# A change to a kernel

A Trainium2 kernel in Tile. Each change is traced through the code before it is run; then its result is given, and at the end why.

## The inputs

From the reference program:

~~~python
D_MODEL = 2048
BATCH = 1
SEQ = 128
DEPTH = 2
DEC_BATCH = 1
DEC_SEQ = 256
PAST_LEN = 128
GRID_W = 64
EPS = 1e-6
HEAD_DIM = 128
A_HEADS = D_MODEL // 256
A_KV_HEADS = A_HEADS // 4
A_WIDTH = A_HEADS * HEAD_DIM
KV_WIDTH = A_KV_HEADS * HEAD_DIM
Q_BLOCK = 128
ROPE_THETA = 10000.0
ATTN_SCALE = HEAD_DIM ** -0.5
CHUNK = 128
B_GROUPS = 4
B_WIDTH = D_MODEL // 4
B_GC = B_WIDTH // B_GROUPS
POOL_WINDOWS = (2, 4, 8, 16)
C_GROUPS = 4
C_WIDTH = D_MODEL // 4
C_GC = C_WIDTH // C_GROUPS
N_BRANCH = 3
IN_SPLITS = (A_WIDTH, KV_WIDTH, KV_WIDTH, A_WIDTH, B_WIDTH, B_WIDTH, B_WIDTH, C_WIDTH, C_WIDTH)
IN_COLS = 2 * A_WIDTH + 2 * KV_WIDTH + 3 * B_WIDTH + 2 * C_WIDTH
kernel_name = "hybrid_ctx_prefix_gqa_sgu_pool_step"
_drawn_inputs = setup_inputs
def setup_inputs(seed: int = 0) -> dict:
    key = jax.random.key(seed)
    ks = jax.random.split(key, 32)
    nrm = jax.random.normal
    f32 = jnp.float32
    d = D_MODEL
    return {
        "x_prompt": nrm(ks[0], (BATCH, SEQ, d), f32),
        "x_sample": nrm(ks[1], (DEC_BATCH, DEC_SEQ, d), f32),
        "cache_k": nrm(ks[2], (DEC_BATCH, DEPTH, PAST_LEN, A_KV_HEADS, HEAD_DIM), f32),
        "cache_v": nrm(ks[3], (DEC_BATCH, DEPTH, PAST_LEN, A_KV_HEADS, HEAD_DIM), f32),
        "c": nrm(ks[4], (DEC_BATCH, d), f32),
        "c_ctx": nrm(ks[5], (d,), f32),
        "norm_w": 1.0 + 0.02 * nrm(ks[6], (DEPTH, d), f32),
        "w_ada": 0.5 * d ** -0.5 * nrm(ks[7], (DEPTH, d, 3 * d), f32),
        "b_ada": 0.01 * nrm(ks[8], (DEPTH, 3 * d), f32),
        "w_in": d ** -0.5 * nrm(ks[9], (DEPTH, d, IN_COLS), f32),
        "q_norm_w": 1.0 + 0.02 * nrm(ks[10], (DEPTH, HEAD_DIM), f32),
        "k_norm_w": 1.0 + 0.02 * nrm(ks[11], (DEPTH, HEAD_DIM), f32),
        "sgu_norm_w": 1.0 + 0.02 * nrm(ks[12], (DEPTH, B_WIDTH), f32),
        "w_sgu": CHUNK ** -0.5 * nrm(ks[13], (DEPTH, B_GROUPS, CHUNK, CHUNK), f32),
        "b_sgu": 0.02 * nrm(ks[14], (DEPTH, B_GROUPS, CHUNK), f32),
        "w_pool": C_GC ** -0.5 * nrm(ks[15], (DEPTH, C_GROUPS, C_GC, C_GC), f32),
        "pool_scale": 1.0 + 0.02 * nrm(ks[16], (DEPTH, C_WIDTH), f32),
        "w_br_a": A_WIDTH ** -0.5 * nrm(ks[17], (DEPTH, A_WIDTH, d), f32),
        "w_br_b": B_WIDTH ** -0.5 * nrm(ks[18], (DEPTH, B_WIDTH, d), f32),
        "w_br_c": C_WIDTH ** -0.5 * nrm(ks[19], (DEPTH, C_WIDTH, d), f32),
        "w_merge": d ** -0.5 * nrm(ks[20], (DEPTH, d, N_BRANCH * d), f32),
        "b_merge": 0.01 * nrm(ks[21], (DEPTH, N_BRANCH * d), f32),
        "w_out": d ** -0.5 * nrm(ks[22], (DEPTH, d, d), f32),
        "final_norm_w": 1.0 + 0.02 * nrm(ks[23], (d,), f32),
    }
def setup_inputs(seed=0):
    import zlib
    import numpy as np
    out = dict(_drawn_inputs(seed))
    spreads = {}
    factors = {'cache_k': 8.0,
     'cache_v': 7.779,
     'norm_w': 2.845,
     'b_ada': 4.164,
     'q_norm_w': 8.0,
     'k_norm_w': 7.696,
     'sgu_norm_w': 8.0,
     'b_sgu': 8.0,
     'pool_scale': 8.0,
     'b_merge': 8.0,
     'final_norm_w': 8.193}
    for name, (base, spread) in spreads.items():
        noise = np.random.default_rng([zlib.crc32(name.encode()), seed]).standard_normal(out[name].shape)
        drawn = base * np.exp(spread * noise) if base else spread * noise
        out[name] = jnp.asarray(drawn.astype(out[name].dtype))
    for name, factor in factors.items():
        out[name] = (out[name] * factor).astype(out[name].dtype)
    return out
~~~

## The kernel

This version passes the check below. Parts that the changes do not touch are left out, as marked.

~~~python
from contextlib import ExitStack
import concourse.bass as bass
import concourse.tile as tile
from concourse import mybir
from concourse.masks import make_identity
from concourse._compat import with_exitstack
F32 = mybir.dt.float32
F32R = mybir.dt.float32r
I32 = mybir.dt.int32
AF = mybir.ActivationFunctionType
ALU = mybir.AluOpType
AX = mybir.AxisListType
P = 128
D = 2048
KC = D // P
T = 384
EPS = 1e-6
SC = 128 ** -0.5
DEPTH = 2
C_Q, C_K, C_GA, C_U, C_VB, C_GB, C_Z, C_GC = 0, 1024, 1536, 2560, 3072, 3584, 4096, 4608
ZW = 408
N_STREAM = 673
GROUPS = ((0, 0, 128), (1, 128, 384))
@with_exitstack
def hybrid_kernel(ctx: ExitStack, tc: tile.TileContext, x_t, cond_t, cond, vecs_t, cache_kt, cache_v, w_stream,
                  q_norm_w, k_norm_w, sgu_pool_t, b_sgu, rope_tab, edge_tab, y_t, state_k, state_v, order):
    nc = tc.nc
    PE, ACT, DVE, POOL, SP = nc.tensor, nc.scalar, nc.vector, nc.gpsimd, nc.sync
    ctx.enter_context(tc.manual_schedule())
    const = ctx.enter_context(tc.tile_pool(name="const", bufs=1))
    lay = ctx.enter_context(tc.tile_pool(name="lay", bufs=2))
    wraw = ctx.enter_context(tc.tile_pool(name="wraw", bufs=6))
    wsplit = ctx.enter_context(tc.tile_pool(name="wsplit", bufs=3))
    big = ctx.enter_context(tc.tile_pool(name="big", bufs=20))
    mid = ctx.enter_context(tc.tile_pool(name="mid", bufs=6))
    small = ctx.enter_context(tc.tile_pool(name="small", bufs=16))
    psum = ctx.enter_context(tc.tile_pool(name="psum", bufs=8, space=bass.MemoryType.PSUM))
    uid = [0]
    def nm(s):
        uid[0] += 1
        return f"{s}_{uid[0]}"
    def unit(dt=F32, shape=(P, 4, T)):
        return big.tile(list(shape), dt, tag="u6", name=nm("u"))
    def s2(shape=(P, 512)):
        return mid.tile(list(shape), F32, tag="s2", name=nm("s"))
    def sm(n):
        return small.tile([P, 16], F32, tag="sm", name=nm("m"))[:, :n]
    def bank():
        return psum.tile([P, 512], F32, tag="b", name=nm("b"))
    def rsqrt_from_sum(ss, n, width, out, scratch):
        v, a = scratch
        DVE.tensor_scalar(v, ss, 1.0 / n, EPS, ALU.mult, ALU.add)
        DVE.tensor_scalar(a.bitcast(I32), v.bitcast(I32), 1, None, ALU.logical_shift_right)
        DVE.tensor_scalar(out.bitcast(I32), a.bitcast(I32), -1.0, float(0x5F3759DF), ALU.mult, ALU.add)
        for _ in range(3):
            DVE.tensor_tensor(a, out, out, ALU.mult)
            DVE.scalar_tensor_tensor(a, a, -0.5, v, ALU.mult, ALU.mult)
            DVE.scalar_tensor_tensor(out, a, 1.5, out, ALU.add, ALU.mult)
    def split_to(dst_h, dst_l, src):
        ACT.activation(dst_h, src, AF.Copy)
        DVE.tensor_tensor(dst_l, src, dst_h.bitcast(F32), ALU.subtract)
    ident = const.tile([P, P], F32, name="ident")
    make_identity(nc, ident[:])
    ones = const.tile([P, P], F32, name="ones")
    POOL.memset(ones[:], 1.0)
    scT = const.tile([P, KC, 32], F32, name="scT")
    DVE.memset(scT[:], 0.0)
    edge = const.tile([P, 4, 4, 8], F32, name="edge")
    rope = const.tile([P, 2, 2, P], F32, name="rope")
    cols = []
    def load_vectors():
        raw = s2((P, 128))
        SP.dma_start(raw[:, 0:32], cond_t)
        cl = const.tile([P, 2, P], F32, name="cols")
        SP.dma_start(cl[:], vecs_t)
        for l in range(DEPTH):
            v = cl[:, l, :]
            cols.append(dict(norm=v[:, 0:16], ada=v[:, 16:64], merge=v[:, 64:112], pscale=v[:, 112:116],
                             sguw=v[:, 116:120], fin=v[:, 120:128]))
        sg = s2((P, 128))
        ACT.activation(sg[:, 0:32], raw[:, 0:32], AF.Tanh, scale=0.5)
        DVE.tensor_scalar(sg[:, 0:32], sg[:, 0:32], 0.5, 0.5, ALU.mult, ALU.add)
        for g in range(2):
            DVE.tensor_tensor(scT[:, :, g], sg[:, 16 * g:16 * g + 16], raw[:, 16 * g:16 * g + 16], ALU.mult)
        for c in cols:
            DVE.tensor_scalar(c["merge"], c["merge"], 0.5, None, ALU.mult)
    mods = [const.tile([P, 48, 2], F32, name=f"mods{l}") for l in range(DEPTH)]
    part = const.tile([P, 48, 2], F32, name="part")
    sB = const.tile([P, 2, D], F32, name="sB")
    scrap = const.tile([P, 1024], mybir.dt.bfloat16, name="scrap")
    def spread_cond():
        def chunk(g, q):
            sl = sB[:, g, q * 512:(q + 1) * 512]
            sg = s2()
            ACT.activation(sg[:], sl, AF.Tanh, scale=0.5)
            DVE.tensor_scalar(sg[:], sg[:], 0.5, 0.5, ALU.mult, ALU.add)
            DVE.tensor_tensor(sl, sl, sg[:], ALU.mult)
        return [lambda g=g, q=q: chunk(g, q) for q in range(4) for g in range(2)]
    xt_dram = [x_t, tc.dram_tile([4, P, 4, T], F32, name="xt")]
    items = []
    later = {}
    side = []
    pos = [0]
    def after(fn, delay=1):
        later.setdefault(pos[0] + delay, []).append(fn)
    def step_side():
        while side:
            try:
                next(side[0])
                return
            except StopIteration:
                side.pop(0)
    def drain(gen):
        for _ in gen:
            pass
        if gen in side:
            side.remove(gen)
    class Item:
        def __init__(self, srcs, mm=None, pre=None, post=None, split=True, before=None, wide=False):
            self.srcs, self.mm, self.pre, self.post, self.split = srcs, mm, pre, post, split
            self.before, self.wide, self.ready = before, wide, None
            self.width, self.H, self.early = 1024, None, False
    loaded = [0]
    lowq = []
    have = set()
    def load_upto(n):
        while loaded[0] < min(n, len(items)):
            it = items[loaded[0]]
            loaded[0] += 1
            if it.wide:
                it.raw = unit(shape=(P, 1024))
            else:
                it.raw = wraw.tile([P, 1024], F32, tag="raw", name=nm("raw"))
            n_col = it.srcs[-1][1]
            SP.dma_start(it.raw[:, :n_col], w_stream[len(order), :, :n_col])
            order.append(it.srcs)
    def do_split(it):
        ready = not it.ready or it.ready()
        if it.pre and ready and not it.early:
            it.pre(it)
        if it.split and not it.H and (ready or it.early):
            it.H = wsplit.tile([P, 1024], F32R, tag="H", name=nm("H"))
            it.L = wsplit.tile([P, 1024], F32R, tag="L", name=nm("L"))
# ... lines 144 to 147 left out
    def run_items(n_wide, wide_ahead, ahead=5, ahead_split=2):
        n = len(items)
        for i, it in enumerate(items):
            it.idx = i
        sp, inflight = 0, 0
        for i in range(n):
            while lowq and lowq[0][0].idx < i:
                lowq.pop(0)[1]()
            load_upto(i + 1 + (wide_ahead if i < n_wide - wide_ahead else ahead))
            pos[0] = i
            it = items[i]
            inflight -= it.split
            while sp < n and (sp <= i or inflight + items[sp].split <= ahead_split) and sp < loaded[0]:
                if not do_split(items[sp]):
                    assert sp > i
                    break
                inflight += items[sp].split
                sp += 1
            if it.before:
                it.before()
            if it.mm:
                it.mm(it)
            if it.post:
                it.post()
            for fn in later.pop(i, []):
                fn()
            step_side()
            if it.split and lowq:
                lowq.pop(0)[1]()
        i = n
        while later:
            pos[0] = i
            for fn in later.pop(i, []):
                fn()
            i += 1
    def three(ps, lh, ll, rh, rl, first, last):
        PE.matmul(ps, lh, rh, start=first, stop=False)
        PE.matmul(ps, lh, rl, start=False, stop=False)
        PE.matmul(ps, ll, rh, start=False, stop=last)
    def hslice(u, kk, t):
        return u[kk // 4][:, kk % 4, t * P:(t + 1) * P]
    def tok_strip(w, col, h, post, sizes=(2,) * 8):
        st = {}
        def mk(k0, nk):
            def mm(it):
                if k0 == 0:
                    st["ps"] = [bank() for _ in range(3)]
                for k in range(nk):
                    kk = k0 + k
                    for t in range(3):
                        three(st["ps"][t][:], hslice(h[0], kk, t), hslice(h[1], kk, t),
                              it.H[:, k * 512:(k + 1) * 512], it.L[:, k * 512:(k + 1) * 512], kk == 0, kk == 15)
            return mm
        out, k0 = [], 0
        for nk in sizes:
            it = Item([(0, 512 * nk, w, k0, nk, col, 512)], mk(k0, nk),
                      post=(lambda: post(st["ps"])) if k0 + nk == 16 else None)
            it.width = 512 * nk
            it.chunks = list(range(k0, k0 + nk))
            out.append(it)
            k0 += nk
        return out
    def t_strip(w, col, act, K, post, before=None):
        st = {}
        n_p = K // 512
        def mk(i):
            def mm(it):
                if i == 0:
                    st["ps"] = [bank() for _ in range(2)]
                for n in range(2):
                    for k in range(4):
                        kk = 4 * i + k
                        rh, rl = act[0][kk // 4][:, kk % 4, :], act[1][kk // 4][:, kk % 4, :]
                        o = k * 256 + n * P
                        ps = st["ps"][n][:, :T]
                        wh, wl = it.H[:, o:o + P], it.L[:, o:o + P]
                        PE.matmul(ps, wh, rh, start=(kk == 0), stop=False)
                        PE.matmul(ps, wh, rl, start=False, stop=False)
                        PE.matmul(ps, wl, rh, start=False, stop=(kk == 4 * n_p - 1))
            return mm
        return [Item([(0, 1024, w, 4 * i, 4, col, 256)], mk(i),
                     before=before if i == 0 else None,
                     post=(lambda: post(st["ps"])) if i == n_p - 1 else None) for i in range(n_p)]
    def ada_strip(l, c0, n=4):
        st = {}
        w = n * P
        nk = 1024 // w
        def mk(i):
            def mm(it):
                if i == 0:
                    st["ps"] = bank()
                for k in range(nk):
                    kk = nk * i + k
                    cg = kk % 4
                    PE.matmul(st["ps"][32 * cg:32 * cg + 32, :w], scT[:, kk, :], it.raw[:, k * w:(k + 1) * w],
                              start=(kk < 4), stop=(kk >= 12))
            return mm
        def post():
            e = s2()
            ACT.activation(e[:, :w], st["ps"][:, :w], AF.Copy)
            def fin():
                pc = bank()
                for j in range(n):
                    PE.transpose(pc[:, j * P:(j + 1) * P], e[:, j * P:(j + 1) * P], ident[:])
                m = mods[l][:, c0:c0 + n, :]
                DVE.tensor_reduce(m, pc[:, 0:w].rearrange("p (k c r) -> p k r c", c=4, r=32)[:, :, 0:2, :],
                                  axis=AX.X, op=ALU.add)
                DVE.tensor_tensor(m, m, cols[l]["ada"][:, c0:c0 + n].unsqueeze(2).to_broadcast([P, n, 2]), ALU.add)
                have.update((l, k) for k in range(c0, c0 + n))
                if c0 >= 32:
                    DVE.tensor_scalar(m, m, 0.25, None, ALU.mult)
                if 16 <= c0 < 32:
                    DVE.scalar_tensor_tensor(
                        m, m, 1.0, cols[l]["norm"][:, c0 - 16:c0 - 16 + n].unsqueeze(2).to_broadcast([P, n, 2]),
                        ALU.add, ALU.mult)
            after(fin, 1)
        n_p = 16 // nk
        return [Item([(0, 1024, ("w_ada", l), i * nk, nk, c0 * P, w)], mk(i), split=False,
                     wide=True, post=post if i == n_p - 1 else None) for i in range(n_p)]
    def ada_col(l, c):
        def mk(hf):
            def pre(it):
                for g in range(2):
                    lowq.append((it, lambda g=g: step(it, g)))
            def step(it, g):
                m = mods[l][:, c, g:g + 1]
                init, dst = ((cols[l]["ada"][:, c:c + 1], part[:, c, g:g + 1]), (part[:, c, g:g + 1], m))[hf]
                DVE.tensor_tensor_reduce(scrap[:], it.raw[:], sB[:, g, hf * 1024:(hf + 1) * 1024], 1.0, init,
                                         ALU.mult, ALU.add, dst)
                if hf and g:
                    have.add((l, c))
                    if c >= 32:
                        mm = mods[l][:, c, :]
                        DVE.tensor_scalar(mm, mm, 0.25, None, ALU.mult)
                    if 16 <= c < 32:
                        mm = mods[l][:, c, :]
                        DVE.scalar_tensor_tensor(
                            mm, mm, 1.0, cols[l]["norm"][:, c - 16:c - 15].to_broadcast([P, 2]), ALU.add, ALU.mult)
            return pre
        return [Item([(0, 1024, ("w_ada_t", l), 8 * hf, 8, c * P, P)], pre=mk(hf), split=False) for hf in range(2)]
    def mix(base, extra, every, skip=0):
        out = []
        ex = list(extra)
        for j, b in enumerate(base):
            out.append(b)
            if j >= skip and (j - skip) % every == every - 1 and ex:
                out.append(ex.pop(0))
        return out, ex
    def token_rstd(parts):
        ps = bank()
        for t in range(3):
            for i, a in enumerate(parts):
                PE.matmul(ps[:, 2 * t:2 * t + 2], a[:, t * P:(t + 1) * P], ones[:, 0:2], start=(i == 0),
                          stop=(i == len(parts) - 1))
        rs = sm(6)
        rsqrt_from_sum(ps[:, 0:6], D, 6, rs, (sm(6), sm(6)))
        dg = s2()
        for t in range(3):
            DVE.tensor_scalar(dg[:, t * P:(t + 1) * P], ident[:], rs[:, 2 * t:2 * t + 1], None, ALU.mult)
        return dg
    def spread_rstd(dg, raw=False):
        pr = bank()
        PE.matmul(pr[:, :T], ones[:], dg[:, :T], start=True, stop=True)
        if raw:
            return pr
        rb = s2()
        DVE.tensor_copy(rb[:, :T], pr[:, :T])
        return rb
    def h_chunks(l, kks, xT, rb, h):
        ts = []
        for kk in kks:
            t = s2()
            DVE.tensor_tensor(t[:, :T], xT[kk // 4][:, kk % 4, :], rb[:, :T], ALU.mult)
            ts.append(t)
        for kk, t in zip(kks, ts):
            f = s2()
            dh, dl = h[0][kk // 4][:, kk % 4, :], h[1][kk // 4][:, kk % 4, :]
            for g, lo, hi in GROUPS:
                sh, a = mods[l][:, kk, g:g + 1], mods[l][:, 16 + kk, g:g + 1]
                ACT.activation(dh[:, lo:hi], t[:, lo:hi], AF.Identity, bias=sh, scale=a)
                DVE.tensor_scalar(f[:, lo:hi], t[:, lo:hi], a, sh, ALU.mult, ALU.add)
            DVE.tensor_tensor(dl, f[:, :T], dh.bitcast(F32), ALU.subtract)
    def transpose_heads(raw, nh, dst):
        for hd in range(nh):
            ps = bank()
            for t in range(3):
                PE.transpose(ps[:, t * P:(t + 1) * P], raw[:, t, hd * P:(hd + 1) * P], ident[:])
            ACT.activation(dst(hd), ps[:, :T], AF.Copy)
            yield
    def qk_task(l, raw, nh, w_src, dst, is_k):
        wb = s2((P, 128))
        POOL.dma_start(wb[:, :P], w_src.partition_broadcast(P))
        sq = unit(shape=(P, 3, nh * P))
# ... lines 341 to 369 left out
        yield
        DVE.tensor_tensor(raw[:, 1:3, :], raw[:, 1:3, :], sq[:, 1:3, :], ALU.add)
        yield
        yield
        yield
        yield from transpose_heads(raw, nh, dst)
    def kv_task(l, raw, kT, v_sb):
        POOL.dma_start(kT[:, :, T:512], cache_kt[l])
        POOL.dma_start(v_sb[:, 3, :], cache_v[0, l].rearrange("s h d -> s (h d)"))
        POOL.dma_start(state_v[0, l].rearrange("s h d -> s (h d)"), v_sb[:, 0, :])
        yield from qk_task(l, raw, 2, k_norm_w[l], lambda hd: kT[:, hd, 0:T], True)
    def attn_task(g, qT, kT, v_sb, out):
        pend = []
        def tick(n):
            while pend and len(pend) > n:
                pend.pop(0)()
        for t in range(3):
            k0, nk, vt = ((0, 128, (0,)), (128, 384, (1, 2, 3)), (128, 384, (1, 2, 3)))[t]
# ... lines 388 to 414 left out
            yield
        while pend:
            tick(len(pend) - 1)
            yield
    state = {}
    def load_x():
        xT = [unit() for _ in range(4)]
        for u in range(4):
            SP.dma_start(xT[u][:], x_t[u])
        return xT
    def sum_x(xT):
        acc = s2()
        tot = None
        for u in range(4):
            sq = unit()
            ACT.activation(sq[:], xT[u][:], AF.Square)
            if u:
                DVE.tensor_tensor(tot[:], tot[:], sq[:], ALU.add)
            else:
                tot = sq
        DVE.tensor_tensor(tot[:, 0:2, :], tot[:, 0:2, :], tot[:, 2:4, :], ALU.add)
        DVE.tensor_tensor(acc[:, :T], tot[:, 0, :], tot[:, 1, :], ALU.add)
        def first():
            dg = token_rstd([acc])
            def second():
                state["xT"], state["rb"] = xT, spread_rstd(dg)
            after(second, 2)
        after(first, 2)
    def layer(l):
        Wi, Wm, Wo = ("w_in", l), ("w_merge", l), ("w_out", l)
        L = {}
        seq = []
        hH, hL = [None] * 4, [None] * 4
        h = (hH, hL)
        def h_pre(kks):
            def pre(it):
                if kks[0] == 0:
                    L["xT"], L["rb"] = state["xT"], state["rb"]
                if kks[0] % 4 == 0:
                    u = kks[0] // 4
                    hH[u], hL[u] = unit(F32R), unit(F32R)
                h_chunks(l, kks, L["xT"], L["rb"], h)
                if kks[-1] == 15:
                    L.pop("xT")
                    state.clear()
            return pre
        def h_ready(kks):
            return lambda: ((kks[0] > 0 or "rb" in state)
                            and all((l, k + o) in have for k in kks for o in (0, 16)))
# ... lines 464 to 469 left out
        def kv_post(ps):
            kr = unit(shape=(P, 3, 256))
            v_sb = lay.tile([P, 4, 256], F32, tag="v", name=nm("v"), bufs=1)
            kT = lay.tile([P, 2, 512], F32, tag="kT", name=nm("kT"), bufs=1)
# ... lines 474 to 478 left out
        def q_post(g):
            def post(ps):
                q = unit(shape=(P, 3, 512))
                evac3(q, ps)
                def task():
                    qT = unit()
                    yield from qk_task(l, q, 4, q_norm_w[l], lambda hd: qT[:, hd, :], False)
                    L["at", g] = unit()
                    yield from attn_task(g, qT, L["kT"], L["v"], L["at", g])
                L["att", g] = task()
                side.append(L["att", g])
# ... lines 490 to 496 left out
        def z_post(j):
            def post(ps):
                for n in range(2):
                    g = 2 * j + n
                    z = unit(shape=(P, 3, ZW))
                    for lo, hi in ((0, 8), (136, 144), (400, 408)):
                        POOL.memset(z[:, 0, lo:hi], 0.0)
                    ACT.activation(z[:, 0, 8:136], ps[n][:, 0:128], AF.Copy)
                    ACT.activation(z[:, 0, 144:400], ps[n][:, 128:T], AF.Copy)
                    zpad[g] = z
                if j == 1:
                    L["pool"] = pool_gen()
                    side.insert(0, L["pool"])
            return post
        def pool_gen():
            dT, lc = unit(), L["lc"]
            for g in range(4):
                z = zpad.pop(g)
                w, cur = 2, 0
                for step in range(g + 1):
                    w = 2 << step
                    n = ZW - w + 1
                    dst = 1 + step % 2
                    DVE.tensor_tensor(z[:, dst, 0:n], z[:, cur, 0:n], z[:, cur, w // 2:w // 2 + n], ALU.add)
                    cur = dst
                o = w // 2
                for e, lo in enumerate((8, 128, 144, 392)):
                    ed = z[:, cur, lo - o:lo - o + 8]
                    DVE.tensor_tensor(ed, ed, edge[:, g, e, :], ALU.mult)
                for lo, a, b in ((8, 0, 128), (144, 128, T)):
                    DVE.scalar_tensor_tensor(dT[:, g, a:b], z[:, cur, lo - o:lo - o + b - a], 1.0 / w,
                                             z[:, 0, lo:lo + b - a], ALU.mult, ALU.subtract)
                yield
            yield
            cpre = unit()
            L["cpre"] = cpre
            for g in range(4):
                ps = bank()
                PE.matmul(ps[:, :T], lc[:, 1, g * P:(g + 1) * P], dT[:, g, :], start=True, stop=True)
                ACT.activation(cpre[:, g, :], ps[:, :T], AF.Copy, scale=cols[l]["pscale"][:, g:g + 1])
                if g < 3:
                    yield
            if "gcp" in L:
                yield
                L["c"] = (unit(F32R), unit(F32R))
                for g in range(4):
                    silu_mul(L["gcp"][:, g, :], cpre[:, g, :], L["c"][0][:, g, :], L["c"][1][:, g, :])
                    if g < 3:
                        yield
        def silu_mul(src, other, dst_h, dst_l):
# ... lines 547 to 551 left out
            DVE.tensor_tensor(dst_l, sg[:, :T], dst_h.bitcast(F32), ALU.subtract)
        def spread(fn):
            fn(0)
            after(lambda: fn(1), 1)
        def gc_post(j):
            def post(ps):
                if j == 0:
                    drain(L["pool"])
                    L["c"] = (unit(F32R), unit(F32R))
                def one(n):
                    g = 2 * j + n
                    silu_mul(ps[n][:, :T], L["cpre"][:, g, :], L["c"][0][:, g, :], L["c"][1][:, g, :])
                spread(one)
# ... lines 565 to 591 left out
                        DVE.tensor_tensor(mx[:, g, :], mx[:, g, :], L["up"][:, g, :], ALU.mult)
# ... lines 593 to 596 left out
        def u_post(j):
            def post(ps):
                if j == 0:
                    drain(L["sgu"])
                for n in range(2):
                    m = L["mx"][:, 2 * j + n, :]
                    DVE.tensor_tensor(m, m, ps[n][:, :T], ALU.mult)
            return post
        def gb_post(j):
            def post(ps):
                if j == 0:
                    drain(L["sgu"])
                    L["b"] = (unit(F32R), unit(F32R))
                def one(n):
                    g = 2 * j + n
                    silu_mul(ps[n][:, :T], L["mx"][:, g, :], L["b"][0][:, g, :], L["b"][1][:, g, :])
                spread(one)
            return post
        def ga_post(j):
            def post(ps):
                if "a" not in L:
                    L["a"] = ([None, None], [None, None])
                if j in (0, 2):
                    L["a"][0][j // 2], L["a"][1][j // 2] = unit(F32R), unit(F32R)
                    drain(L["att", j // 2])
                def one(n):
                    hd = 2 * j + n
                    silu_mul(ps[n][:, :T], L["at", hd // 4][:, hd % 4, :],
                             L["a"][0][hd // 4][:, hd % 4, :], L["a"][1][hd // 4][:, hd % 4, :])
                spread(one)
# ... lines 627 to 629 left out
        def merge(br, wbr, K, act, first, last, before=None):
            out = []
            for j in range(8):
                G = {}
# ... lines 634 to 667 left out
        class Lazy:
            def __init__(self, key, i):
                self.key, self.i = key, i
            def __getitem__(self, k):
                v = L[self.key][self.i]
                return v[k] if isinstance(v, list) else v
        xn = [None] * 4
        X = {}
        def xload(j):
            r = unit(shape=(P, 2, T))
            POOL.dma_start(r[:], xt_dram[l][j // 2][:, 2 * (j % 2):2 * (j % 2) + 2, :])
            X[j] = r
        def out_post(j):
            def post(ps):
                if j == 0:
                    X["acc"] = s2()
                assert all((l, 32 + 2 * j + n) in have for n in range(2))
                r = X.pop(j)
                def one(n):
                    ch = 2 * j + n
                    if ch % 4 == 0:
                        xn[ch // 4] = unit()
                    dst = xn[ch // 4][:, ch % 4, :]
                    for g, lo, hi in GROUPS:
                        DVE.scalar_tensor_tensor(dst[:, lo:hi], ps[n][:, lo:hi], mods[l][:, 32 + ch, g:g + 1],
                                                 r[:, n, lo:hi], ALU.mult, ALU.add)
                    if ch == 0:
                        ACT.activation(X["acc"][:, :T], dst, AF.Square)
                    else:
                        sq = s2()
                        ACT.activation(sq[:, :T], dst, AF.Square)
                        if ch == KC - 1:
                            X["last"] = sq
                        else:
                            DVE.tensor_tensor(X["acc"][:, :T], X["acc"][:, :T], sq[:, :T], ALU.add)
                    if l + 1 < DEPTH and ch % 4 == 3:
                        POOL.dma_start(xt_dram[l + 1][ch // 4], xn[ch // 4][:])
                    if l + 1 == DEPTH:
                        ACT.activation(dst, dst, AF.Copy, scale=cols[ch // 8]["fin"][:, ch % 8:ch % 8 + 1])
                if j == 7:
                    one(0)
                    one(1)
                    if l + 1 < DEPTH:
                        def first():
                            dg = token_rstd([X["acc"], X["last"]])
                            def second():
                                state["xT"], state["rb"] = xn, spread_rstd(dg)
                            after(second, 5)
                        after(first, 3)
                    else:
                        final_out([X["acc"], X["last"]], xn)
                    return
                spread(one)
                xload(j + 1)
            return post
        def t_part(k0, nk, lo, hi):
            cols_of = [(C_GC, C_U)[n // 4] + (n % 4) * P for n in range(lo, hi)]
            w = (hi - lo) * P
            srcs, o = [], 0
            for q in range(lo, hi, 4):
                e = min(q + 4, hi)
                srcs.append((o, o + (e - q) * P * nk, Wi, k0, nk, cols_of[q - lo], (e - q) * P))
                o += (e - q) * P * nk
            assert nk == 1 or len(srcs) == 1
            def mm(it):
                for pair in range(lo, hi, 2):
                    ps = [bank() for _ in range(2)]
                    for n in range(2):
                        for k in range(nk):
                            rh, rl = hH[(k0 + k) // 4][:, (k0 + k) % 4, :], hL[(k0 + k) // 4][:, (k0 + k) % 4, :]
                            c0 = k * w + (pair + n - lo) * P
                            wh, wl = it.H[:, c0:c0 + P], it.L[:, c0:c0 + P]
                            PE.matmul(ps[n][:, :T], wh, rh, start=(k == 0), stop=False)
                            PE.matmul(ps[n][:, :T], wh, rl, start=False, stop=False)
                            PE.matmul(ps[n][:, :T], wl, rh, start=False, stop=(k == nk - 1))
                    for n in range(pair, pair + 2):
                        key = ("gcp", "up")[n // 4]
                        if key not in L:
                            L[key] = unit()
                        dst = L[key][:, n % 4, :]
                        if k0 == 0:
                            ACT.activation(dst, ps[n - pair][:, :T], AF.Copy)
                        else:
                            DVE.tensor_tensor(dst, dst, ps[n - pair][:, :T], ALU.add)
            return Item(srcs, mm)
        kv = tok_strip(Wi, C_K, h, kv_post, (1, 1) + (2,) * 7 if l == 0 else (2,) * 8)
        for it in kv:
            it.pre, it.ready, it.early = h_pre(it.chunks), h_ready(it.chunks), l > 0
        zs = t_strip(Wi, C_Z, h, D, z_post(0)) + t_strip(Wi, C_Z + 256, h, D, z_post(1))
        zs[0].before = lconst
        if l == 0:
            head = [[kv[b], t_part(b, 1, 0, 8)] for b in range(2)]
            head += [[kv[2], t_part(2, 2, 0, 4), t_part(2, 2, 4, 8)]]
            head += [[kv[2 * g + 1], kv[2 * g + 2]] + [t_part(4 * g, 4, q, q + 2) for q in range(0, 8, 2)]
                     for g in range(1, 4)]
            seq += zs
        else:
            head = [it for g in range(4) for it in (kv[2 * g], kv[2 * g + 1], zs[g], zs[4 + g])]
        seq += tok_strip(Wi, C_VB, h, vb_post)
        seq += tok_strip(Wi, C_Q + 512, h, q_post(1))
        seq += tok_strip(Wi, C_Q, h, q_post(0))
        if l:
# ... lines 770 to 785 left out
    def final_out(parts, xn):
        rb = spread_rstd(token_rstd(parts), raw=True)
        for u in range(4):
            for lo, hi in (((0, 1), (1, 2), (2, 4)) if u == 0 else ((0, 2), (2, 4))):
                y = xn[u][:, lo:hi, :]
                DVE.tensor_tensor(y, y, rb[:, :T].unsqueeze(1).to_broadcast([P, hi - lo, T]), ALU.mult)
                SP.dma_start(y_t[u, :, lo:hi, :], y)
    head_a, rest_a = layer(0)
    head_b, rest_b = layer(1)
    gate0 = [it for c in range(32, 48) for it in ada_col(0, c)]
    items += ada_strip(0, 0, 1) + ada_strip(0, 16, 1)
    nexts = [ada_strip(0, 1, 1) + ada_strip(0, 17, 1), ada_strip(0, 2, 2) + ada_strip(0, 18, 2)]
    nexts += [ada_strip(0, 4 * g) + ada_strip(0, 16 + 4 * g) for g in range(1, 4)] + [[]]
    SPREAD = [[4, 0], [3, 2], [3, 4, 6], [3, 3, 5, 5, 0, 0], [5, 3, 5, 5, 0, 0], [0, 0, 0, 0, 0, 0]]
    for b in range(6):
        nxt, blk = nexts[b], head_a[b]
        for j, it in enumerate(blk):
            m = SPREAD[b][j]
            items += nxt[:m]
            nxt = nxt[m:]
            items.append(it)
        items += nxt
    n_wide = len(items)
    extra = gate0 + [it for c in range(16) for o in (0, 16) for it in ada_col(1, c + o)]
    body, left = mix(rest_a, extra, 2, 24)
    assert not left
    rest_a[10].before = lambda: POOL.dma_start(sB[:], cond.partition_broadcast(P))
    rest_a[16].before = lambda: lowq.extend((rest_a[40], fn) for fn in spread_cond())
    items += body
    items += ada_strip(1, 32) + ada_strip(1, 36, 2)
    items += head_b
    extra = [it for c in range(38, 48) for it in ada_col(1, c)]
    body, left = mix(rest_b, extra, 3)
    assert not left
    items += body
    load_vectors()
    xT0 = load_x()
    load_upto(8)
    sum_x(xT0)
    POOL.dma_start(rope[:], rope_tab)
    POOL.dma_start(edge[:], edge_tab)
    run_items(n_wide, 9)
_OUTS = [((4, 128, 4, 384), 'float32'), ((1, 2, 128, 2, 128), 'float32'), ((1, 2, 128, 2, 128), 'float32')]
def _rope_table():
    import numpy as np
    t = np.arange(256)
    inv = (np.float32(10000.0) ** (-np.arange(32, dtype=np.float32) / np.float32(32))).astype(np.float32)
    ar = (t // 64).astype(np.float32)[:, None] * inv[None, :]
    ac = (t % 64).astype(np.float32)[:, None] * inv[None, :]
    cos = np.concatenate([np.cos(ar), np.cos(ar), np.cos(ac), np.cos(ac)], 1)
    sin = np.concatenate([-np.sin(ar), np.sin(ar), -np.sin(ac), np.sin(ac)], 1)
    tab = np.stack([cos, sin], 1).astype(np.float32)
    return np.ascontiguousarray(tab.reshape(2, 128, 2, 128).transpose(1, 0, 2, 3))
# ... lines 839 to 846 left out
def kernel(**inputs):
# ... lines 848 to 862 left out
    srcs = [("x_t", x.reshape(384, 4, 4, 128).transpose(1, 3, 2, 0)),
            ("cond_t", _np.concatenate([v["c_ctx"].reshape(16, 128), v["c"].reshape(16, 128)], 0).T),
            ("cond", _np.stack([v["c_ctx"], v["c"][0]])),
            ("vecs_t", vecs.transpose(2, 0, 1)),
            ("cache_kt", v["cache_k"][0].transpose(0, 3, 2, 1)), ("cache_v", v["cache_v"]),
            ("w_stream", w_stream), ("q_norm_w", v["q_norm_w"]), ("k_norm_w", v["k_norm_w"]),
            ("sgu_pool_t", sgu_pool), ("b_sgu", v["b_sgu"]),
            ("rope_tab", _rope_table()), ("edge_tab", _edge_table())]
    for name, src in srcs:
        a = src if name == "w_stream" else _np.ascontiguousarray(src)
        arrays[f"in_{name}_dram"] = a
        args.append(nc.dram_tensor(f"in_{name}_dram", a.shape, _mybir.dt.from_np(a.dtype), kind="ExternalInput").ap())
    for i, (shape, dtype) in enumerate(_OUTS):
        dt = _mybir.dt.from_np(_np.dtype(dtype))
        args.append(nc.dram_tensor(f"out_{i}_dram", shape, dt, kind="ExternalOutput").ap())
# ... lines 878 to 881 left out
    for i, srcs in enumerate(order):
        for lo, hi, (name, l), k0, nk, c0, w in srcs:
# ... lines 884 to 894 left out
~~~

## The check

Each version is built for the chip and then run in the instruction-level simulator with its race detector on. The run must end, and the outputs must be finite and agree with the reference within bounds. A version can fail by a data race, a semaphore race, a deadlock, NaN or inf, wrong values, a read of memory that it has not written, or a refusal by the build. The simulator fills memory that was never written with NaN and refuses most reads of bytes that still belong to an earlier tile. Tile gives a tile its slot at its first write; tiles of one tag take their slots in the order in which the code first writes them, while other ready work may be reordered; a deadlock over slots is found when the kernel is built.

## Change 1, to the kernel above

~~~diff
--- before.py
+++ after.py
@@ -19,7 +19,7 @@
 DEPTH = 2
 C_Q, C_K, C_GA, C_U, C_VB, C_GB, C_Z, C_GC = 0, 1024, 1536, 2560, 3072, 3584, 4096, 4608
 ZW = 408
-N_STREAM = 673
+N_STREAM = 674
 GROUPS = ((0, 0, 128), (1, 128, 384))
 @with_exitstack
 def hybrid_kernel(ctx: ExitStack, tc: tile.TileContext, x_t, cond_t, cond, vecs_t, cache_kt, cache_v, w_stream,
@@ -33,6 +33,7 @@
     wsplit = ctx.enter_context(tc.tile_pool(name="wsplit", bufs=3))
     big = ctx.enter_context(tc.tile_pool(name="big", bufs=20))
     mid = ctx.enter_context(tc.tile_pool(name="mid", bufs=6))
+    sbp = ctx.enter_context(tc.tile_pool(name="sbp", bufs=4))
     small = ctx.enter_context(tc.tile_pool(name="small", bufs=16))
     psum = ctx.enter_context(tc.tile_pool(name="psum", bufs=8, space=bass.MemoryType.PSUM))
     uid = [0]
@@ -63,6 +64,10 @@
     make_identity(nc, ident[:])
     ones = const.tile([P, P], F32, name="ones")
     POOL.memset(ones[:], 1.0)
+    eps = const.tile([P, 1], F32, name="eps")
+    POOL.memset(eps[:], EPS)
+    sel = const.tile([P, 2], F32, name="sel")
+    DVE.tensor_reduce(sel[:], ident.rearrange("p (c r) -> p r c", r=32)[:, 0:2, :], axis=AX.X, op=ALU.add)
     scT = const.tile([P, KC, 32], F32, name="scT")
     DVE.memset(scT[:], 0.0)
     edge = const.tile([P, 4, 4, 8], F32, name="edge")
@@ -84,18 +89,24 @@
             DVE.tensor_tensor(scT[:, :, g], sg[:, 16 * g:16 * g + 16], raw[:, 16 * g:16 * g + 16], ALU.mult)
         for c in cols:
             DVE.tensor_scalar(c["merge"], c["merge"], 0.5, None, ALU.mult)
+        ACT.activation(sm(1), eps[:], AF.Sqrt)
     mods = [const.tile([P, 48, 2], F32, name=f"mods{l}") for l in range(DEPTH)]
     part = const.tile([P, 48, 2], F32, name="part")
-    sB = const.tile([P, 2, D], F32, name="sB")
+    sB = {}
     scrap = const.tile([P, 1024], mybir.dt.bfloat16, name="scrap")
     def spread_cond():
         def chunk(g, q):
-            sl = sB[:, g, q * 512:(q + 1) * 512]
+            sl = sB[g, q // 2][:, (q % 2) * 512:(q % 2 + 1) * 512]
             sg = s2()
             ACT.activation(sg[:], sl, AF.Tanh, scale=0.5)
             DVE.tensor_scalar(sg[:], sg[:], 0.5, 0.5, ALU.mult, ALU.add)
             DVE.tensor_tensor(sl, sl, sg[:], ALU.mult)
         return [lambda g=g, q=q: chunk(g, q) for q in range(4) for g in range(2)]
+    def load_cond():
+        for g in range(2):
+            for hf in range(2):
+                sB[g, hf] = sbp.tile([P, 1024], F32, tag="sb", name=nm("sb"))
+                POOL.dma_start(sB[g, hf][:], cond[g, hf * 1024:(hf + 1) * 1024].partition_broadcast(P))
     xt_dram = [x_t, tc.dram_tile([4, P, 4, T], F32, name="xt")]
     items = []
     later = {}
@@ -121,14 +132,23 @@
             self.before, self.wide, self.ready = before, wide, None
             self.width, self.H, self.early = 1024, None, False
     loaded = [0]
+    wide = [0]
     lowq = []
+    midq = []
     have = set()
+    def midpoint():
+        while midq:
+            midq.pop(0)()
     def load_upto(n):
         while loaded[0] < min(n, len(items)):
             it = items[loaded[0]]
             loaded[0] += 1
             if it.wide:
-                it.raw = unit(shape=(P, 1024))
+                wide[0] += 1
+                if wide[0] % 9 in (1, 3, 5, 7):
+                    it.raw = sbp.tile([P, 1024], F32, tag="sb", name=nm("sb"))
+                else:
+                    it.raw = unit(shape=(P, 1024))
             else:
                 it.raw = wraw.tile([P, 1024], F32, tag="raw", name=nm("raw"))
             n_col = it.srcs[-1][1]
@@ -167,6 +187,7 @@
                 it.before()
             if it.mm:
                 it.mm(it)
+            midpoint()
             if it.post:
                 it.post()
             for fn in later.pop(i, []):
@@ -193,6 +214,8 @@
                 if k0 == 0:
                     st["ps"] = [bank() for _ in range(3)]
                 for k in range(nk):
+                    if k:
+                        midpoint()
                     kk = k0 + k
                     for t in range(3):
                         three(st["ps"][t][:], hslice(h[0], kk, t), hslice(h[1], kk, t),
@@ -207,27 +230,29 @@
             out.append(it)
             k0 += nk
         return out
-    def t_strip(w, col, act, K, post, before=None):
+    def t_strip(w, col, act, K, post, before=None, i0=0):
         st = {}
         n_p = K // 512
         def mk(i):
             def mm(it):
-                if i == 0:
+                if i == i0:
                     st["ps"] = [bank() for _ in range(2)]
                 for n in range(2):
+                    if n:
+                        midpoint()
                     for k in range(4):
                         kk = 4 * i + k
                         rh, rl = act[0][kk // 4][:, kk % 4, :], act[1][kk // 4][:, kk % 4, :]
                         o = k * 256 + n * P
                         ps = st["ps"][n][:, :T]
                         wh, wl = it.H[:, o:o + P], it.L[:, o:o + P]
-                        PE.matmul(ps, wh, rh, start=(kk == 0), stop=False)
+                        PE.matmul(ps, wh, rh, start=(kk == 4 * i0), stop=False)
                         PE.matmul(ps, wh, rl, start=False, stop=False)
                         PE.matmul(ps, wl, rh, start=False, stop=(kk == 4 * n_p - 1))
             return mm
         return [Item([(0, 1024, w, 4 * i, 4, col, 256)], mk(i),
-                     before=before if i == 0 else None,
-                     post=(lambda: post(st["ps"])) if i == n_p - 1 else None) for i in range(n_p)]
+                     before=before if i == i0 else None,
+                     post=(lambda: post(st["ps"])) if i == n_p - 1 else None) for i in range(i0, n_p)]
     def ada_strip(l, c0, n=4):
         st = {}
         w = n * P
@@ -248,11 +273,10 @@
             def fin():
                 pc = bank()
                 for j in range(n):
-                    PE.transpose(pc[:, j * P:(j + 1) * P], e[:, j * P:(j + 1) * P], ident[:])
+                    PE.matmul(pc[:, 2 * j:2 * j + 2], e[:, j * P:(j + 1) * P], sel[:], start=True, stop=True)
                 m = mods[l][:, c0:c0 + n, :]
-                DVE.tensor_reduce(m, pc[:, 0:w].rearrange("p (k c r) -> p k r c", c=4, r=32)[:, :, 0:2, :],
-                                  axis=AX.X, op=ALU.add)
-                DVE.tensor_tensor(m, m, cols[l]["ada"][:, c0:c0 + n].unsqueeze(2).to_broadcast([P, n, 2]), ALU.add)
+                DVE.tensor_tensor(m, pc[:, 0:2 * n].rearrange("p (k r) -> p k r", r=2),
+                                  cols[l]["ada"][:, c0:c0 + n].unsqueeze(2).to_broadcast([P, n, 2]), ALU.add)
                 have.update((l, k) for k in range(c0, c0 + n))
                 if c0 >= 32:
                     DVE.tensor_scalar(m, m, 0.25, None, ALU.mult)
@@ -260,7 +284,7 @@
                     DVE.scalar_tensor_tensor(
                         m, m, 1.0, cols[l]["norm"][:, c0 - 16:c0 - 16 + n].unsqueeze(2).to_broadcast([P, n, 2]),
                         ALU.add, ALU.mult)
-            after(fin, 1)
+            midq.append(fin)
         n_p = 16 // nk
         return [Item([(0, 1024, ("w_ada", l), i * nk, nk, c0 * P, w)], mk(i), split=False,
                      wide=True, post=post if i == n_p - 1 else None) for i in range(n_p)]
@@ -272,7 +296,7 @@
             def step(it, g):
                 m = mods[l][:, c, g:g + 1]
                 init, dst = ((cols[l]["ada"][:, c:c + 1], part[:, c, g:g + 1]), (part[:, c, g:g + 1], m))[hf]
-                DVE.tensor_tensor_reduce(scrap[:], it.raw[:], sB[:, g, hf * 1024:(hf + 1) * 1024], 1.0, init,
+                DVE.tensor_tensor_reduce(scrap[:], it.raw[:], sB[g, hf][:], 1.0, init,
                                          ALU.mult, ALU.add, dst)
                 if hf and g:
                     have.add((l, c))
@@ -316,6 +340,9 @@
     def h_chunks(l, kks, xT, rb, h):
         ts = []
         for kk in kks:
+            if rb is None:
+                ts.append(xT[kk // 4][:, kk % 4, :])
+                continue
             t = s2()
             DVE.tensor_tensor(t[:, :T], xT[kk // 4][:, kk % 4, :], rb[:, :T], ALU.mult)
             ts.append(t)
@@ -374,8 +401,11 @@
         yield
         yield from transpose_heads(raw, nh, dst)
     def kv_task(l, raw, kT, v_sb):
-        POOL.dma_start(kT[:, :, T:512], cache_kt[l])
-        POOL.dma_start(v_sb[:, 3, :], cache_v[0, l].rearrange("s h d -> s (h d)"))
+        SP.dma_start(kT[:, :, T:512], cache_kt[l])
+        SP.dma_start(v_sb[:, 3, :], cache_v[0, l].rearrange("s h d -> s (h d)"))
+        if l == 0:
+            SP.dma_start(rope[:], rope_tab)
+            SP.dma_start(edge[:], edge_tab)
         POOL.dma_start(state_v[0, l].rearrange("s h d -> s (h d)"), v_sb[:, 0, :])
         yield from qk_task(l, raw, 2, k_norm_w[l], lambda hd: kT[:, hd, 0:T], True)
     def attn_task(g, qT, kT, v_sb, out):
@@ -420,26 +450,33 @@
     def load_x():
         xT = [unit() for _ in range(4)]
         for u in range(4):
-            SP.dma_start(xT[u][:], x_t[u])
+            for q in range(2):
+                SP.dma_start(xT[u][:, 2 * q:2 * q + 2, :], x_t[u, :, 2 * q:2 * q + 2, :])
         return xT
     def sum_x(xT):
-        acc = s2()
-        tot = None
+        ps = bank()
         for u in range(4):
-            sq = unit()
-            ACT.activation(sq[:], xT[u][:], AF.Square)
-            if u:
-                DVE.tensor_tensor(tot[:], tot[:], sq[:], ALU.add)
-            else:
-                tot = sq
-        DVE.tensor_tensor(tot[:, 0:2, :], tot[:, 0:2, :], tot[:, 2:4, :], ALU.add)
-        DVE.tensor_tensor(acc[:, :T], tot[:, 0, :], tot[:, 1, :], ALU.add)
-        def first():
-            dg = token_rstd([acc])
-            def second():
-                state["xT"], state["rb"] = xT, spread_rstd(dg)
-            after(second, 2)
-        after(first, 2)
+            for q in range(2):
+                sq = unit(shape=(P, 2, T))
+                ACT.activation(sq[:], xT[u][:, 2 * q:2 * q + 2, :], AF.Square)
+                DVE.tensor_tensor(sq[:, 0, :], sq[:, 0, :], sq[:, 1, :], ALU.add)
+                PE.matmul(ps[:, :T], ones[:], sq[:, 0, :], start=(u + q == 0), stop=(u + q == 4))
+        y, v, a = s2(), s2(), s2()
+        ACT.activation(y[:, :T], ps[:, :T], AF.Sqrt, scale=1.0 / D, bias=eps[:])
+        DVE.tensor_scalar(v[:, :T], ps[:, :T], 1.0 / D, EPS, ALU.mult, ALU.add)
+        DVE.reciprocal(y[:, :T], y[:, :T])
+        DVE.tensor_tensor(a[:, :T], y[:, :T], y[:, :T], ALU.mult)
+        DVE.scalar_tensor_tensor(a[:, :T], a[:, :T], -0.5, v[:, :T], ALU.mult, ALU.mult)
+        DVE.scalar_tensor_tensor(y[:, :T], a[:, :T], 1.5, y[:, :T], ALU.add, ALU.mult)
+        def scale(u, lo, hi):
+            t = xT[u][:, lo:hi, :]
+            DVE.tensor_tensor(t, t, y[:, :T].unsqueeze(1).to_broadcast([P, hi - lo, T]), ALU.mult)
+        scale(0, 0, 1)
+        scale(0, 1, 2)
+        after(lambda: scale(0, 2, 4), 3)
+        for u in range(1, 4):
+            after(lambda u=u: scale(u, 0, 4), 8 + 4 * u)
+        state["xT"], state["rb"] = xT, None
     def layer(l):
         Wi, Wm, Wo = ("w_in", l), ("w_merge", l), ("w_out", l)
         L = {}
@@ -501,8 +538,11 @@
                     z = unit(shape=(P, 3, ZW))
                     for lo, hi in ((0, 8), (136, 144), (400, 408)):
                         POOL.memset(z[:, 0, lo:hi], 0.0)
-                    ACT.activation(z[:, 0, 8:136], ps[n][:, 0:128], AF.Copy)
-                    ACT.activation(z[:, 0, 144:400], ps[n][:, 128:T], AF.Copy)
+                    for o, lo, hi in ((8, 0, 128), (16, 128, T)):
+                        if "zp" in L:
+                            DVE.tensor_tensor(z[:, 0, o + lo:o + hi], ps[n][:, lo:hi], L["zp"][:, g, lo:hi], ALU.add)
+                        else:
+                            ACT.activation(z[:, 0, o + lo:o + hi], ps[n][:, lo:hi], AF.Copy)
                     zpad[g] = z
                 if j == 1:
                     L["pool"] = pool_gen()
@@ -721,7 +761,7 @@
                 xload(j + 1)
             return post
         def t_part(k0, nk, lo, hi):
-            cols_of = [(C_GC, C_U)[n // 4] + (n % 4) * P for n in range(lo, hi)]
+            cols_of = [(C_GC, C_U, C_Z)[n // 4] + (n % 4) * P for n in range(lo, hi)]
             w = (hi - lo) * P
             srcs, o = [], 0
             for q in range(lo, hi, 4):
@@ -731,6 +771,8 @@
             assert nk == 1 or len(srcs) == 1
             def mm(it):
                 for pair in range(lo, hi, 2):
+                    if pair > lo:
+                        midpoint()
                     ps = [bank() for _ in range(2)]
                     for n in range(2):
                         for k in range(nk):
@@ -741,7 +783,7 @@
                             PE.matmul(ps[n][:, :T], wh, rl, start=False, stop=False)
                             PE.matmul(ps[n][:, :T], wl, rh, start=False, stop=(k == nk - 1))
                     for n in range(pair, pair + 2):
-                        key = ("gcp", "up")[n // 4]
+                        key = ("gcp", "up", "zp")[n // 4]
                         if key not in L:
                             L[key] = unit()
                         dst = L[key][:, n % 4, :]
@@ -752,12 +794,14 @@
             return Item(srcs, mm)
         kv = tok_strip(Wi, C_K, h, kv_post, (1, 1) + (2,) * 7 if l == 0 else (2,) * 8)
         for it in kv:
-            it.pre, it.ready, it.early = h_pre(it.chunks), h_ready(it.chunks), l > 0
-        zs = t_strip(Wi, C_Z, h, D, z_post(0)) + t_strip(Wi, C_Z + 256, h, D, z_post(1))
+            it.pre, it.ready, it.early = h_pre(it.chunks), h_ready(it.chunks), True
+        i0 = 1 - l
+        zs = t_strip(Wi, C_Z, h, D, z_post(0), i0=i0) + t_strip(Wi, C_Z + 256, h, D, z_post(1), i0=i0)
         zs[0].before = lconst
         if l == 0:
-            head = [[kv[b], t_part(b, 1, 0, 8)] for b in range(2)]
-            head += [[kv[2], t_part(2, 2, 0, 4), t_part(2, 2, 4, 8)]]
+            head = [[kv[0], t_part(0, 1, 0, 4), t_part(0, 1, 4, 8)]]
+            head += [[kv[1], t_part(1, 1, 0, 8), t_part(0, 2, 8, 12)]]
+            head += [[kv[2], t_part(2, 2, 0, 4), t_part(2, 2, 4, 8), t_part(2, 2, 8, 12)]]
             head += [[kv[2 * g + 1], kv[2 * g + 2]] + [t_part(4 * g, 4, q, q + 2) for q in range(0, 8, 2)]
                      for g in range(1, 4)]
             seq += zs
@@ -793,10 +837,11 @@
     head_a, rest_a = layer(0)
     head_b, rest_b = layer(1)
     gate0 = [it for c in range(32, 48) for it in ada_col(0, c)]
-    items += ada_strip(0, 0, 1) + ada_strip(0, 16, 1)
-    nexts = [ada_strip(0, 1, 1) + ada_strip(0, 17, 1), ada_strip(0, 2, 2) + ada_strip(0, 18, 2)]
-    nexts += [ada_strip(0, 4 * g) + ada_strip(0, 16 + 4 * g) for g in range(1, 4)] + [[]]
-    SPREAD = [[4, 0], [3, 2], [3, 4, 6], [3, 3, 5, 5, 0, 0], [5, 3, 5, 5, 0, 0], [0, 0, 0, 0, 0, 0]]
+    def ada_pair(c, n):
+        return ada_strip(0, 16 + c, n) + ada_strip(0, c, n)
+    items += ada_pair(0, 1)
+    nexts = [ada_pair(1, 1), ada_pair(2, 2)] + [ada_pair(4 * g, 4) for g in range(1, 4)] + [[]]
+    SPREAD = [[2, 2, 0], [3, 4, 1], [4, 4, 4, 4], [4, 4, 4, 4, 0, 0], [4, 4, 4, 4, 0, 0], [0, 0, 0, 0, 0, 0]]
     for b in range(6):
         nxt, blk = nexts[b], head_a[b]
         for j, it in enumerate(blk):
@@ -807,10 +852,10 @@
         items += nxt
     n_wide = len(items)
     extra = gate0 + [it for c in range(16) for o in (0, 16) for it in ada_col(1, c + o)]
-    body, left = mix(rest_a, extra, 2, 24)
+    body, left = mix(rest_a, extra, 2, 20)
     assert not left
-    rest_a[10].before = lambda: POOL.dma_start(sB[:], cond.partition_broadcast(P))
-    rest_a[16].before = lambda: lowq.extend((rest_a[40], fn) for fn in spread_cond())
+    rest_a[6].before = load_cond
+    rest_a[12].before = lambda: lowq.extend((rest_a[40], fn) for fn in spread_cond())
     items += body
     items += ada_strip(1, 32) + ada_strip(1, 36, 2)
     items += head_b
@@ -822,8 +867,6 @@
     xT0 = load_x()
     load_upto(8)
     sum_x(xT0)
-    POOL.dma_start(rope[:], rope_tab)
-    POOL.dma_start(edge[:], edge_tab)
     run_items(n_wide, 9)
 _OUTS = [((4, 128, 4, 384), 'float32'), ((1, 2, 128, 2, 128), 'float32'), ((1, 2, 128, 2, 128), 'float32')]
 def _rope_table():
~~~

### Trace

1. The diff, in order.
- `N_STREAM` goes from 673 to 674.
- New pool `sbp`, tag "sb", 4 slots of [128,1024] F32.
- New const tiles `eps` and `sel`.
- `load_vectors` gains an ACT Sqrt into `sm(1)`.
- `sB` turns from a const tile into a dict of "sb" tiles, filled by `load_cond` on the POOL queue. `spread_cond` is re-indexed.
- `load_upto` sends wide items with `wide[0] % 9 in (1, 3, 5, 7)` to tag "sb", the others to tag "u6".
- `midq`/`midpoint` replace `after(fin, 1)` in `ada_strip`. `t_strip` gains `i0`.
- `fin` uses a matmul with `sel` in place of transposes and a reduce.
- `ada_col` reads `sB[g, hf]`. `h_chunks` accepts `rb is None`.
- `kv_task` loads the cache, `rope` and `edge` on SP.
- `load_x` halves its DMAs. `sum_x` sums through PE and scales `xT` in place.
- `z_post` adds `L["zp"]`. `t_part` covers `C_Z`. Head, `SPREAD`, `mix` skip and the `before` positions change.

2. Does the stream length agree? In layer 0 the `t_part` items of the first three blocks go from 1+1+2 = 4 to 2+2+3 = 7, and the two `t_strip` lists for z each lose one item. The net is +3-2 = +1, which gives 674. The count agrees.

3. `sel`: the identity viewed as [128, r, c] with r=32, sliced `0:2`, reduces over c (4 values) to [128,2], and row p holds 1 where p mod 32 is r. `make_identity` writes `ident` first, and Tile orders the read. In `fin`, `e[:, block].T @ sel` sums partitions r, 32+r, 64+r and 96+r, the same four partial sums as before. Each product is a single start/stop matmul into its own two columns. The Trainium skill's PSUM page says that a starting matmul clears bits, not data, over the bank, so the earlier columns keep their values. Correct.

4. `sum_x`: `start=(u + q == 0)` is true only for u=0, q=0, and `stop=(u + q == 4)` only for u=3, q=1. Eight matmuls accumulate in one bank, 384 columns of F32 = 1536 bytes. `ones.T @ sq` gives every partition the token sum. sqrt, reciprocal and one Newton step yield the rstd, and `eps` is memset beforehand. Only one tensor input at a time comes from PSUM. Fine.

5. Are the `xT` scalings emitted before `h_chunks` reads them? Chunks 0 and 1 are scaled at once; 2 and 3 at position 3; units 1, 2, 3 at positions 12, 16, 20. Item indices: wides 0-3, 4-5, kv[0] at 6, wides 7-8, two parts at 9-10, wides 11-13, kv[1] at 14, wides 15-18, part 19, wide 20, part 21, wides 22-25, kv[2] at 26. Chunks 4 to 7 belong to kv[3] and kv[4]; their modulation comes from the 16 wides of block 2, ending at 40, and kv[3] is at 46. `h_ready` blocks an earlier pre through `have`, so every scale precedes its reader.

6. Is `have` set before the item that asserts it? The last strip of `ada_pair(0, 1)` posts at item 3; its `fin` runs at item 4's `midpoint()`, ahead of kv[0] at 6. The pair for chunk 1 ends at 8, ahead of 14. Chunks 2 and 3 end at 20, ahead of 26. These orders hold. The inside of `do_split` for `early` items is partly left out.

7. z: `t_part(0, 2, 8, 12)` at item 21 covers k chunks 0-1 and reads hH chunk 1, written by kv[1]'s pre at or before 14. It copies into `L["zp"]`, and `t_part(2, 2, 8, 12)` adds chunks 2-3. `t_strip` with `i0=1` starts at kk=4 with `start=(kk == 4)`. Together all 16 chunks are covered once. In layer 1, i0=0 and "zp" is absent, so the ACT copy branch is used. Destination offsets 8..136 and 144..400 are unchanged.

8. SP queue: could `rope` behind the stream loads stall DVE in a cycle? kv[8] is item n_wide-5. The newest load there is item n_wide, whose wraw slot belonged to item n_wide-6, already split in emission order. The rope DMA therefore waits only for earlier-coded work. No cycle there.

9. Who holds the four "sb" slots over time? The head wides number 4 + 4 + 8 + 3*16 = 64. The last of them, number 64 (64 % 9 = 1), is an "sb" tile. All head "sb" tiles are read by matmuls coded before rest_a[6], so `load_cond` can take the four slots for `sB[0,0], sB[0,1], sB[1,0], sB[1,1]`.

10. When are those four released? The readers are `spread_cond`, then `DVE.tensor_tensor_reduce(scrap[:], it.raw[:], sB[g, hf][:], ...)` for every `ada_col`. That includes `extra = [it for c in range(38, 48) for it in ada_col(1, c)]`, mixed into `rest_b`. All four tiles stay live until column 47 or close to it.

11. Is an "sb" tile asked for in between? `items += ada_strip(1, 32) + ada_strip(1, 36, 2)` adds 8 + 4 wide items, numbers 65 to 76, since `ada_strip` always sets `wide=True`. 65 % 9 = 2 takes "u6". 66 % 9 = 3 takes `sbp.tile(..., tag="sb")`, and so do 68, 70, 73 and 75. Their loads come after `body` of layer 0, so long after `load_cond`.

12. Does number 66 ever get its slot? Its first write is the SP DMA `SP.dma_start(it.raw[:, :n_col], w_stream[...])`. The four slots hold the sB tiles. The oldest, `sB[0,0]`, is freed after the last layer-1 `ada_col` with hf=0, on DVE. That instruction also reads its own `it.raw`, loaded by an SP DMA coded after number 66's. SP issues in order, so SP waits for DVE and DVE waits for SP. Before the change `sB` was a const tile and all wides were "u6", so this wait did not exist.

13. Could another order break the cycle? Tiles of one tag are first written in code order, and number 66's write follows the sB writes. Number 66's own matmul feeds `mods[1]`, which `out_post` needs, and head_b's weights queue behind it. No release of an sB tile is reachable first.

14. Space: the 16 KiB const `sB` becomes the 16 KiB `sbp` pool; the growth is `eps` and `sel` only, a few bytes. No refusal of space follows from the printed lines.

15. Weighing: the arithmetic, the stream count and the head ordering close. The slot cycle on tag "sb" at wide number 66 is certain on every schedule and is met at build. The forecast is a deadlock over slots.

Verdict before the run: it deadlocks (chance of passing: 4 in 100).

### Result

The version deadlocked.

~~~text
DeadlockException: Deadlock detected!
Tile sb_1479_9446 (needed by I-9447, InstDMACopy from kernel.py::155) is waiting for a slot of tag 'sb' of pool 'sbp' (bufs=4); all of that tag's slots are held by sb_339_1856, sb_340_1858, sb_341_1860, sb_342_1862.
If the tiles on a line above must be live at the same time, raise bufs= for their tag or give some of them another tag.
  line 921, in kernel: with _tile.TileContext(nc) as tc:
~~~

## Trying a fix

Step 12 found this fault: sb_1479_9446, first written by I-9447, is the "sb" tile of wide number 66, and sb_339_1856, sb_340_1858, sb_341_1860 and sb_342_1862 are the four sB tiles. Wides loaded once sB is filled must take "u6".

~~~diff
--- before.py
+++ after.py
@@ -146,5 +146,5 @@
             if it.wide:
                 wide[0] += 1
-                if wide[0] % 9 in (1, 3, 5, 7):
+                if not sB and wide[0] % 9 in (1, 3, 5, 7):
                     it.raw = sbp.tile([P, 1024], F32, tag="sb", name=nm("sb"))
                 else:
~~~

The 64 head wides load while sB is empty and keep their split of tags. Numbers 65 to 76 load after load_cond, so no fifth "sb" tile is requested while sB lives. They return to "u6", as in the passing kernel, with at most about six loaded at once and no added space. The remaining risk is pressure on the 20 "u6" slots or a fault hidden behind the deadlock. Both look unlikely. Chance of passing: 87 in 100.

The patched version read memory that it had not written, or went out of bounds.

~~~text
RuntimeError: Attempt to read data for sbuf tensor raw_29_193 (id: 45) accessed memory that's partially uninitialized
~~~

### A second try, on top of the first

The slot deadlock no longer shows; a fault that it hid does. Counting the names of nm gives raw_29 to item 9, t_part(0, 1, 0, 4): 3 in load_vectors, 4 in load_x, 8 in load_upto(8), 12 in sum_x, then items 8 and 9. With nk = 1 and four column blocks its srcs end at 512, so load_upto writes 512 columns, while Item leaves width at 1024. The split, likely in the left-out lines of do_split, reads raw to width, as the 512 * nk set by tok_strip suggests. The change's new head line set it off: the earlier t_part(b, 1, 0, 8) filled 1024 columns. Item 10, t_part(0, 1, 4, 8), has the same slip. The repair must give every part the width its sources fill, which t_part already holds in o.

~~~diff
--- before.py
+++ after.py
@@ -792,5 +792,7 @@
                         else:
                             DVE.tensor_tensor(dst, dst, ps[n - pair][:, :T], ALU.add)
-            return Item(srcs, mm)
+            it = Item(srcs, mm)
+            it.width = o
+            return it
         kv = tok_strip(Wi, C_K, h, kv_post, (1, 1) + (2,) * 7 if l == 0 else (2,) * 8)
         for it in kv:
~~~

Items 9 and 10 now get width 512. Their matmuls index columns 0 to 511 of H and L, so nothing beyond the split is read. Every other part sums to 1024 and is unchanged. No tile or slot is added. That do_split limits its reads by width rests on left-out lines, though kv[0] already depends on it. A later numerical or ordering fault in the rebuilt head is the remaining risk. Chance of passing: 84 in 100.

The patched version passed the check.

The run confirms both patches together; the first alone failed, the second alone was not run, and the patched version was not run on a chip. They cure the faults without added order. The `not sB` test gives up tag "sb" for wides 66, 68, 70, 73 and 75, which return to "u6"; the head keeps its sharing. The width patch gives up nothing. That the split reads to `width` still rests on left-out lines, though the pass supports it.

## Why change 1 failed

The deciding rule is that a tile takes its slot at its first write and tiles of one tag do so in code order; it comes from the check's text. A request made while the holders of all the slots still have readers coded behind it cannot be met when those readers themselves wait on the request. Here they do: the last `ada_col` readers of each sB tile need loads that stand behind number 66's on the in-order SP queue. The passing kernel was protected by a const `sB` and by wides that all used `unit`.

The second fault falls under another rule of the check: a version can fail by a read of memory that it has not written, so what is split must be no wider than what has been written, here by the load. In the passing kernel each `t_part` item filled all 1024 columns, which matched the default `width` of `Item`. The matmuls of the two short parts index only the first 512 columns of `H` and `L`, so the columns beyond were likely split but never used.

On a chip. The build stops while the instructions are being ordered, so no program exists and nothing reaches a chip.

The trace in hindsight. No number from the trace needs changing for the first fault: steps 9 to 13 decided it, and they hold. The result settles that ordering did not stop on the SP loads of `kv_task` (step 8).

Step 6 rested partly on the left-out part of `do_split`. The trace checked the count of stream items (step 2) but not how many columns each new item loads, so it missed `t_part(0, 1, 0, 4)` and `t_part(0, 1, 4, 8)`. The deadlock hid that fault at the build. The first repair brought it to light, and the patched version passed once `width` followed the sources.

To carry over. When a long-lived tile moves from a const pool to a tag shared with streamed loads, number every later request of that tag. For each one that falls between the first write and the last read of the tiles that fill its slots, check that some slot's last read can happen without that request or anything queued behind it. When a streamed item is cut into smaller ones, check that its declared width shrinks with its load.
